# A change to a kernel

A Trainium2 kernel in Tile. Each change is traced through the code before it is run; then its result is given, and at the end why.

## The inputs

From the reference program:

~~~python
D_MODEL = 1024
BATCH = 1
SEQ = 512
DEPTH = 1
GRID_W = 64
CTX_LEN = 256
N_Q_HEADS = 8
N_KV_HEADS = 2
HEAD_DIM = 64
GROUP = N_Q_HEADS // N_KV_HEADS
ATTN_DIM = N_Q_HEADS * HEAD_DIM
KV_DIM = N_KV_HEADS * HEAD_DIM
CONV_DIM = D_MODEL - ATTN_DIM
MIX_DIM = ATTN_DIM + CONV_DIM
CONV_K = 3
OFF_K = ATTN_DIM
OFF_V = OFF_K + KV_DIM
OFF_B = OFF_V + KV_DIM
OFF_C = OFF_B + CONV_DIM
OFF_U = OFF_C + CONV_DIM
MIX_IN_DIM = OFF_U + CONV_DIM
D_FF = 2816
N_MOD = 9
ROPE_THETA = 10000.0
Q_BLOCK = 128
ATTN_SCALE = HEAD_DIM ** -0.5
EPS = 1e-6
D_MIX = D_MODEL
RET_HEADS = 4
RET_WIDTH = D_MIX // 2
RET_DK = RET_WIDTH // RET_HEADS
RET_DV = RET_WIDTH // RET_HEADS
GLA_HEADS = 4
GLA_WIDTH = D_MIX - RET_WIDTH
GLA_DV = GLA_WIDTH // GLA_HEADS
GLA_DK = GLA_DV // 2
GLA_RANK = 16
GLA_GATE_NORM = 16.0
CHUNK = 64
ROPE_BASE = 10000.0
N_KEYS = 128
N_EXPERTS = N_KEYS * N_KEYS
PEER_HEADS = 8
PEER_TOPK = 16
PEER_DQ = 256
PEER_BLOCK = 128
N_MOD_2 = 6
IN_COLS = sum(IN_SIZES)
def setup_inputs(seed=0):
    out = dict(first_inputs(seed))
    for name, value in second_inputs(seed + 1).items():
        if name != "x":
            out[name + "_2"] = value
    return out
def setup_inputs(seed=0):
    import zlib
    import numpy as np
    out = dict(_drawn_inputs(seed))
    spreads = {}
    factors = {'norm_ffn1': 4.836,
     'q_norm': 8.0,
     'k_norm': 8.0,
     'attn_out_norm': 3.888,
     'conv_out_norm': 3.896,
     'norm_ffn2': 5.283,
     'norm1_w_2': 5.11,
     'norm2_w_2': 4.561,
     'gla_gk_bias_f_2': 7.121,
     'gla_gk_bias_b_2': 7.716,
     'norm_f_w_2': 2.837}
    for name, (base, spread) in spreads.items():
        noise = np.random.default_rng([zlib.crc32(name.encode()), seed]).standard_normal(out[name].shape)
        drawn = base * np.exp(spread * noise) if base else spread * noise
        out[name] = __import__('jax').numpy.asarray(drawn.astype(out[name].dtype))
    for name, factor in factors.items():
        out[name] = (out[name] * factor).astype(out[name].dtype)
    return out
~~~

## The kernel

This version passes the check below. Parts that the changes do not touch are left out, as marked.

~~~python
from contextlib import ExitStack
import numpy as np
import concourse.bass as bass
import concourse.tile as tile
from concourse import mybir
F32 = mybir.dt.float32
F16 = mybir.dt.float16
U32 = mybir.dt.uint32
I32 = mybir.dt.int32
AF = mybir.ActivationFunctionType
ALU = mybir.AluOpType
AX = mybir.AxisListType.X
MUL, ADD, SUB = ALU.mult, ALU.add, ALU.subtract
P = 128
D = 1024
KT = 8
T = 512
NT = 4
TC = 256
DFF = 2816
NJ = 22
EPS = 1e-6
NEG = -3.0e38
WS = 64.0
AS = 0.125
US = 4.0
GS = 16.0
GPAT = "DPDP"
# ... lines 29 to 48 left out
    def rope(nf):
        inv = (f(10000.0) ** (-np.arange(nf, dtype=f) / f(nf))).astype(f)
        ang = np.concatenate([row[:, None] * inv, col[:, None] * inv], 1).astype(f)
        return [a.reshape(NT, P, 2 * nf).transpose(1, 0, 2).reshape(P, -1).astype(f) for a in (np.cos(ang), np.sin(ang))]
# ... lines 53 to 62 left out
class Rot:
    def __init__(self, items):
        self.items, self.i = items, 0
    def __call__(self):
        r = self.items[self.i % len(self.items)]
        self.i += 1
        return r
def shp(ap, shape):
    if len(shape) == 1:
        return ap
    names = "abcde"[:len(shape)]
    return ap.rearrange(f"p ({' '.join(names)}) -> p {' '.join(names)}", **dict(zip(names, shape)))
class Buf:
    def __init__(self, ap, off, n):
        self.ap, self.off, self.n = ap, off, n
    def f(self, *shape, at=0):
        n = int(np.prod(shape))
        assert at + n <= self.n
        return shp(self.ap[:, at:at + n], shape)
    def h(self, *shape, at=0):
        n = int(np.prod(shape))
        assert at % 2 == 0 and n % 2 == 0 and at + n <= 2 * self.n
        return shp(self.ap[:, at // 2:(at + n) // 2].bitcast(F16), shape)
    def u(self, *shape, at=0):
        n = int(np.prod(shape))
        return shp(self.ap[:, at:at + n].bitcast(U32), shape)
NARENA = 51900
def build(tc, A, cst, coff, out, stop=None, dbg=None):
# ... lines 91 to 93 left out
    sb = es.enter_context(tc.tile_pool(name="sb", bufs=1))
    psp = es.enter_context(tc.tile_pool(name="psp", bufs=1, space=bass.MemoryType.PSUM))
    drp = es.enter_context(tc.tile_pool(name="drp", bufs=1, space=bass.MemoryType.DRAM))
    es.enter_context(tc.manual_schedule())
    es.enter_context(nc.allow_non_contiguous_dma(reason="strided weight tiles"))
    V, S, G, PE, SP = nc.vector, nc.scalar, nc.gpsimd, nc.tensor, nc.sync
    arena = sb.tile([P, NARENA], F32, name="arena")
    holes = [(0, NARENA)]
    def al(n, top=False):
        n = -(-n // 8) * 8
        for i in (range(len(holes) - 1, -1, -1) if top else range(len(holes))):
            o, m = holes[i]
            if m >= n:
                if top:
                    holes[i] = (o, m - n)
                    b = Buf(arena[:, o + m - n:o + m], o + m - n, n)
                else:
                    holes[i] = (o + n, m - n)
                    b = Buf(arena[:, o:o + n], o, n)
                if holes[i][1] == 0:
                    holes.pop(i)
                return b
        raise MemoryError(f"arena: {n} wanted, {holes}")
    def fr(*bs):
        for b in bs:
            holes.append((b.off, b.n))
        holes.sort()
        i = 0
        while i + 1 < len(holes):
            if holes[i][0] + holes[i][1] == holes[i + 1][0]:
                holes[i] = (holes[i][0], holes[i][1] + holes[i + 1][1])
                holes.pop(i + 1)
            else:
                i += 1
    def room(n):
        return any(m >= n for _, m in holes)
    banks = [psp.tile([P, 512], F32, name=f"bank{i}") for i in range(8)]
    def checkpoint(name, ap):
        if dbg is not None and name in dbg:
            n = ap.shape[1:]
            o = dbg[name][:ap.shape[0], :int(np.prod(n))]
            if len(n) > 1:
                o = shp(o, tuple(n))
            G.dma_start(o, ap)
        if stop == name:
            raise Stop
    def mm(o, l, r, start=True, stop=True):
        PE.matmul(o, l, r, start=start, stop=stop)
    def tr(o, i):
        PE.transpose(o, i, (ident if i.dtype == F32 else ident16)[:i.shape[0], :i.shape[0]])
    def mm3(o, ws, xs, first=True, last=True):
        n = len(ws)
        for k in range(n):
            (wh, wl), (xh, xl) = ws[k], xs[k]
            mm(o, wh, xh, first and k == 0, False)
            mm(o, wh, xl, False, False)
            mm(o, wl, xh, False, last and k == n - 1)
    def act(o, i, f=AF.Copy, **kw):
        S.activation(o, i, f, **kw)
    flip = [0]
    def copy(o, i):
        flip[0] ^= 1
        if flip[0]:
            act(o, i)
        else:
            V.tensor_copy(o, i)
    def stt(o, a, s, b, op0, op1):
        V.scalar_tensor_tensor(o, a, s, b, op0=op0, op1=op1)
    def tt(o, a, b, op, e=None):
        (e or V).tensor_tensor(o, a, b, op=op)
    def tsc(o, a, s, op, s2=None, op2=None, e=None):
        if op2 is None:
            (e or V).tensor_scalar(o, a, s, None, op0=op)
        else:
            (e or V).tensor_scalar(o, a, s, s2, op0=op, op1=op2)
    W4 = {k: v[0] for k, v in A.items() if len(v.shape) == 4}
    W = {k: (v[0] if len(v.shape) == 3 and v.shape[0] == 1 else v) for k, v in A.items()}
    def cdma(o, key, eng=None):
        a, n = coff[key]
        (eng or S).dma_start(o, cst[:, a:a + n])
    NSTG, NRAW, NSPL = 2, 2, 5
    stg_free = [al(2048) for _ in range(NSTG)]
    raw_free = [al(2048) for _ in range(NRAW)]
    spl_free = [al(2048) for _ in range(NSPL)]
    q_load, q_raw, q_split = [], [], []
    staged, ready = {}, {}
    def pump_load():
        while q_load and stg_free:
            key, fn = q_load.pop(0)
            staged[key] = stg_free.pop(0)
            fn(staged[key])
            q_split.append(key)
        while q_raw and raw_free:
            key, fn = q_raw.pop(0)
            staged[key] = raw_free.pop(0)
            fn(staged[key])
    info = {}
    def pump_split(n=99):
        pump_load()
        while q_split and spl_free and n > 0:
            key = q_split.pop(0)
            b, s = staged.pop(key), spl_free.pop(0)
            m, sc_ = info[key]
            hi, lo = s.h(m), s.h(m, at=s.n)
            for c in range(0, m, 1024):
                e = min(c + 1024, m)
                act(hi[:, c:e], b.f(m)[:, c:e], scale=sc_)
                stt(lo[:, c:e], b.f(m)[:, c:e], sc_, hi[:, c:e], MUL, SUB)
            ready[key] = s
            stg_free.append(b)
            pump_load()
            n -= 1
    def need(key):
        while key not in ready:
            before = len(ready)
            pump_split(1)
            assert len(ready) > before, (key, q_split[:3], len(spl_free), len(stg_free), list(staged))
        return ready[key]
    def need_raw(key):
        pump_load()
        return staged[key]
    def done_raw(key):
        raw_free.append(staged.pop(key))
        pump_load()
    def done(key):
        spl_free.append(ready.pop(key))
    def ring(lst, n, size=2048):
        while len(lst) > n:
            fr(lst.pop())
        while len(lst) < n:
            lst.append(al(size))
    def wload(key, w, r0, nk, c0, ncol, raw=False, scale=WS):
        src = w[r0:r0 + nk * P, c0:c0 + ncol].rearrange("(k p) c -> p k c", p=P)
        info[key] = (nk * ncol, scale)
        (q_raw if raw else q_load).append((key, lambda b: SP.dma_start(b.f(nk, ncol), src)))
    def wk(b, nk, ncol, c0, n=P):
        h, l = b.h(nk, ncol), b.h(nk, ncol, at=2048)
        return [(h[:, k, c0:c0 + n], l[:, k, c0:c0 + n]) for k in range(nk)]
    small = lambda n: al(n).f(n)
    ident, ones, iota = small(P), small(P), small(P)
    ident16 = al(64).h(P)
    vec, mods, mods2, sc, eps, mcol = small(256), small(144), small(96), small(32), small(8)[:, 0:1], small(64)
    rst = al(768).f(768)
    tmpb = [al(512) for _ in range(3)]
    tmps = [b.f(512) for b in tmpb]
    tmp = Rot(tmps)
    m3 = mods.rearrange("p (n j) -> p n j", j=2)
    m23 = mods2.rearrange("p (n j) -> p n j", j=2)
    mcv = mcol.rearrange("p (a k) -> p a k", k=8)
# ... lines 243 to 245 left out
    vi, r = {}, [0, 0]
    def vrow(t, name, ap, n):
        S.dma_start(rows[t][r[t]:r[t] + n, :], ap)
        vi[name] = 128 * t + r[t]
        r[t] += n
# ... lines 251 to 261 left out
    b_xt, b_ct = al(4096), al(2048)
    xtok, ctok = b_xt.f(NT, D), b_ct.f(2, D)
    SP.dma_start(xtok, A["x"][0].rearrange("(a p) d -> p a d", p=P))
    SP.dma_start(ctok, A["ctx"][0].rearrange("(a p) d -> p a d", p=P))
    vrow(1, "b_mod", r8b(A["b_mod_2"]), 48)
    vrow(1, "final_norm", r8(A["final_norm"]), 8)
    vrow(1, "norm1", r8b(A["norm1_w_2"]), 8)
# ... lines 269 to 280 left out
    cols = lambda name, n: vec[:, vi[name]:vi[name] + n]
    scv = sc.rearrange("p (k j) -> p k j", j=4)
    act(sc.rearrange("p (k j) -> p j k", j=4), vec[:, 0:32].rearrange("p (j k) -> p j k", j=4), AF.Silu)
    for n in range(8):
        wload(("ada", n), W["w_ada"], 0, KT, 256 * n, 256, raw=True)
    rest = [("ada", n) for n in range(8, 36)] + [("mod", n) for n in range(24)]
    moditems = list(rest)
    def put_mod():
        if rest:
            kind, n = rest.pop(0)
            wload((kind, n), W["w_ada"] if kind == "ada" else W["w_mod_2"], 0, KT, 256 * n, 256, raw=True)
    for ch in range(11):
        for g in range(2):
            wload(("f1", ch, g), W["w_ffn1_in"], 0, KT, DFF * g + 256 * ch, 256)
            put_mod()
    for n in range(8):
        for hh in range(2):
            wload(("f1o", n, hh), W["w_ffn1_out"], 11 * P * hh, 11, P * n, P)
            put_mod()
            put_mod()
    b_x, b_c = al(4096), al(2048)
    xT, cT = b_x.f(KT, T), b_c.f(KT, TC)
    pump_load()
    bk = Rot(banks)
    for k in range(KT):
        b = bk()
        for a in range(NT):
            tr(b[:, P * a:P * a + P], xtok[:, a, P * k:P * k + P])
        copy(xT[:, k, :], b)
    for k in range(0, KT, 2):
        b = bk()
        for kk in range(2):
            for a in range(2):
                tr(b[:, 256 * kk + P * a:256 * kk + P * a + P], ctok[:, a, P * (k + kk):P * (k + kk) + P])
        copy(cT[:, k:k + 2, :], b.rearrange("p (a b) -> p a b", a=2))
    fr(b_xt, b_ct)
    checkpoint("xT", b_x.f(4096))
    def mods_pe(key, dst, bias, pair, b, b2):
        w = need_raw(key).f(KT, 256)
        for k in range(KT):
            mm(b[0:2, 0:256], scv[:, k, 2 * pair:2 * pair + 2], w[:, k, :], k == 0, k == KT - 1)
        done_raw(key)
        t = tmp()
        act(t[0:2, 0:256], b[0:2, 0:256])
        n0 = key[1] * 2
        for q in range(2):
            tr(b2[:, 2 * q:2 * q + 2], t[0:2, P * q:P * q + P])
        V.tensor_tensor(dst[:, n0:n0 + 2, :], b2[:, 0:4].rearrange("p (n j) -> p n j", j=2),
                        vec[:, bias + n0:bias + n0 + 2].unsqueeze(2).to_broadcast([P, 2, 2]), op=ADD)
    for n in range(8):
        mods_pe(("ada", n), m3, vi["b_ada"], 0, banks[n % 4], banks[4 + n % 4])
    checkpoint("mods01", mods[:, 0:32])
    macc = Rot([rst[:, 0:256], rst[:, 256:512], rst[:, 512:768]])
    def mods_dve(key, bank):
        kind, n = key
        ada = kind == "ada"
        both = n < 20 if ada else n < 8
        pair = 0 if ada else 1
        w = need_raw(key).f(KT, 256)
        accs = []
        for j in range(2 if both else 1):
            acc = macc()
            cl = lambda k: scv[:, k, 2 * pair + j:2 * pair + j + 1]
            tsc(acc, w[:, 0, :], cl(0), MUL)
            for k in range(1, KT):
                stt(acc, w[:, k, :], cl(k), acc, MUL, ADD)
            accs.append(acc)
        done_raw(key)
        return (key, accs, bank)
    def mods_fin(item):
        (kind, n), accs, bank = item
        dst, bias = (m3, vi["b_ada"]) if kind == "ada" else (m23, vi["b_mod"])
        na = len(accs)
        for j, acc in enumerate(accs):
            for q in range(2):
                tr(bank[:, 256 * j + P * q:256 * j + P * q + P], acc[:, P * q:P * q + P])
        d = dst[:, 2 * n:2 * n + 2, 0:na]
        V.tensor_reduce(d.rearrange("p n j -> p j n"), bank[:, 0:256 * na].rearrange("p (j n c) -> p j n c", j=na, n=2),
                        axis=AX, op=ADD)
        tt(d, d, vec[:, bias + 2 * n:bias + 2 * n + 2].unsqueeze(2).to_broadcast([P, 2, na]), ADD)
    pend = []
    def mhook(i):
        if pend:
            mods_fin(pend.pop(0))
        if moditems and moditems[0] in staged:
            pend.append(mods_dve(moditems.pop(0), banks[6 + (i & 1)]))
    def sumsq(srcs, bank, N):
        acc = tmps[0][:, :N]
        act(acc, srcs[0], AF.Square)
        for i, s_ in enumerate(srcs[1:]):
            q = tmps[1 + i % 2][:, :N]
            act(q, s_, AF.Square)
            tt(acc, acc, q, ADD)
        mm(bank[:, :N], ones, acc)
    def rstd(bank, N, n, o):
        act(o, bank[:, :N], AF.Sqrt, bias=eps, scale=1.0 / n)
        V.reciprocal(o, o)
    def split(src, hi, lo, add=0.0):
        if isinstance(add, float):
            act(hi, src)
            tt(lo, src, hi, SUB)
        else:
            act(hi, src, AF.Identity, bias=add)
            stt(lo, src, add, hi, ADD, SUB)
    def norm_mod(src, N, bank, r_, g, m, i_sh, i_sc, j, dst, mc):
        sumsq([src[:, k, :] for k in range(KT)], bank, N)
        rstd(bank, N, D, r_)
        stt(mcv[:, mc, :], m[:, 8 * i_sc:8 * i_sc + 8, j], 1.0, cols(g, 8), ADD, MUL)
        for k in range(KT):
            t = tmp()[:, :N]
            stt(t, src[:, k, :], mcv[:, mc, k:k + 1], r_, MUL, MUL)
            split(t, dst[0][:, k, :], dst[1][:, k, :], m[:, 8 * i_sh + k, j:j + 1])
    def hpair(b, n):
        return b.h(KT, n), b.h(KT, n, at=KT * n)
    hk = lambda h, a=None, b=None: [(h[0][:, k, a:b], h[1][:, k, a:b]) for k in range(h[0].shape[1])]
    b_h, b_hc = al(4096), al(2048)
    hx, hc = hpair(b_h, T), hpair(b_hc, TC)
    norm_mod(xT, T, banks[6], rst[:, 0:512], "norm_ffn1", m3, 0, 1, 0, hx, 0)
    norm_mod(cT, TC, banks[7], rst[:, 512:768], "norm_ffn1", m3, 0, 1, 1, hc, 1)
    checkpoint("h1", hx[0])
    checkpoint("h1l", hx[1])
    def ffn(tag, ctx, hook):
        N = 768 if ctx else 512
        acts = [al(N) for _ in range(NJ)]
        sets = Rot([(banks[0], banks[1], banks[2]), (banks[3], banks[4], banks[5])])
        X, C = hk(hx), (hk(hc) if ctx else None)
        for j in range(NJ):
            ch, jj = divmod(j, 2)
            b0, b1, b2 = sets()
            for g, b in ((0, b0), (1, b1)):
                w = wk(need((tag, ch, g)), KT, 256, P * jj)
                mm3(b, w, X)
                if ctx:
                    mm3(b2[:, 256 * g:256 * g + 256], w, C)
                if jj == 1:
                    done((tag, ch, g))
            a = acts[j]
            ah, al_ = a.h(N), a.h(N, at=N)
            t1 = tmp()
            act(t1, b0, AF.Silu, scale=1.0 / WS)
            stt(t1, b1, AS / WS, t1, MUL, MUL)
            split(t1, ah[:, 0:512], al_[:, 0:512])
            if ctx:
                t2 = tmp()[:, 0:256]
                act(t2, b2[:, 0:256], AF.Silu, scale=1.0 / WS)
                stt(t2, b2[:, 256:512], AS / WS, t2, MUL, MUL)
                split(t2, ah[:, 512:768], al_[:, 512:768])
            hook(2 * j)
            pump_split(1)
            hook(2 * j + 1)
            pump_split(1)
        return acts
    def ffn_out(tag, acts, ctx, gx, gc, hook):
        N = 768 if ctx else 512
        sets = Rot([(banks[0], banks[1]), (banks[2], banks[3])])
        A_ = [(a.h(N), a.h(N, at=N)) for a in acts]
        for n in range(KT):
            b0, b1 = sets()
            for hh in range(2):
                w = wk(need((tag, n, hh)), 11, P, 0)
                aa = A_[11 * hh:11 * hh + 11]
                mm3(b0, w, [(h[:, 0:512], l[:, 0:512]) for h, l in aa], hh == 0, hh == 1)
                if ctx:
                    mm3(b1[:, 0:256], w, [(h[:, 512:768], l[:, 512:768]) for h, l in aa], hh == 0, hh == 1)
                done((tag, n, hh))
                hook(2 * n + hh)
                if hh == 0:
                    pump_split(1)
                hook(2 * n + hh)
            stt(xT[:, n, :], b0, gx[:, n:n + 1], xT[:, n, :], MUL, ADD)
            if ctx:
                stt(cT[:, n, :], b1[:, 0:256], gc[:, n:n + 1], cT[:, n, :], MUL, ADD)
            pump_split(1)
        fr(*acts)
    acts = ffn("f1", True, mhook)
    for ch in range(9):
        wload(("mix", ch), W["w_mix_in"], 0, KT, 256 * ch, 256)
    for n in range(4):
        wload(("mixo", n), W["w_mix_out"], 0, KT, 256 * n, 256)
    for ch in range(11):
# ... lines 461 to 463 left out
        for hh in range(2):
            wload(("f2o", n, hh), W["w_ffn2_out"], 11 * P * hh, 11, P * n, P)
    wload(("inc", "lr"), W["w_in_2"], 0, KT, 3584, 32)
    for ch in (2, 3, 4, 5, 9, 10, 11):
        wload(("inc", ch), W["w_in_2"], 0, KT, 256 * ch, 256)
    for ch in (0, 1, 2, 3, 4, 5, 6, 7, "lr", 8, 9, 10, 11, 12, 13):
# ... lines 470 to 477 left out
    HG = 0.5 / (WS * AS)
    tsc(mcv[:, 2:4, :], m3[:, 16:24, :].rearrange("p k j -> p j k"), HG, MUL)
    ffn_out("f1o", acts, True, mcv[:, 2, :], mcv[:, 3, :], mhook)
    while moditems or pend:
        mhook(0)
        mhook(1)
    checkpoint("modsx", m3[:, :, 0])
    checkpoint("mods2", m23[:, :, 0])
# ... lines 486 to 488 left out
    norm_mod(cT, TC, banks[7], rst[:, 512:768], "norm_mix", m3, 3, 4, 1, hc, 1)
    norm_mod(xT, T, banks[6], rst[:, 0:512], "norm_mix", m3, 3, 4, 0, hx, 0)
# ... lines 491 to 496 left out
    IW = 1.0 / WS
    hxk, hck = hk(hx), hk(hc)
    def tokmm(o, h, tt_, w):
        xs = [(a[:, P * tt_:P * tt_ + P], b[:, P * tt_:P * tt_ + P]) for a, b in h]
        mm3(o, xs, w)
    def put_v(st, src):
        vs = src.rearrange("p (g d) -> p g d", g=2)
        act(v2[:, st, :, 1, :], vs, scale=IW)
        stt(v2[:, st, :, 0, :], vs, IW, v2[:, st, :, 1, :], MUL, SUB)
        G.tensor_copy(v2[:, st, :, 2, :], v2[:, st, :, 0, :])
# ... lines 507 to 512 left out
        b, b2 = banks[2 + 2 * (a % 2)], banks[3 + 2 * (a % 2)]
# ... lines 514 to 519 left out
    for ch in range(3):
# ... lines 521 to 528 left out
    bk = Rot([banks[6], banks[7], banks[0], banks[1]])
    for ch in range(3, 9):
# ... lines 531 to 549 left out
    cdma(b_rp.f(128, at=128), "sin1")
# ... lines 551 to 555 left out
    G.tensor_tensor(sq, allqk, allqk, op=MUL)
    V.tensor_reduce(ss, sq, axis=AX, op=ADD)
    act(ss, ss, AF.Sqrt, bias=eps, scale=1.0 / 64)
# ... lines 559 to 581 left out
    for o, n, src in ((0, 2, kct), (2, NT, rof[:, :, 8:10, :])):
# ... lines 583 to 588 left out
    bk = Rot(banks)
# ... lines 590 to 611 left out
        s_ = spair()
# ... lines 613 to 615 left out
        for j, (c0, c1) in enumerate(((0, 512), (512, 768))):
# ... lines 617 to 620 left out
        for j, (c0, c1) in enumerate(((0, 512), (512, 768))):
            act(p[:, c0:c1], s_[j][:, 0:c1 - c0], AF.Exp, bias=n[:, 2:3], accum_out=sums[:, a, h, j:j + 1])
        return p
    def ptrans(h, a, p):
        if a == 0:
            pT[h] = b_pt[h % 2].h(6, 2, T)
        for c in range(2):
            b = ptr()
            for i in range(3):
                tr(b[:, P * i:P * i + P], p[:, P * (3 * c + i):P * (3 * c + i) + P])
            src = b[:, 0:384].rearrange("p (s t) -> p s t", s=3)
            hi = pT[h][:, 3 * c:3 * c + 3, 0, P * a:P * a + P]
            act(hi, src)
            tt(pT[h][:, 3 * c:3 * c + 3, 1, P * a:P * a + P], src, hi, SUB)
    def pv(h):
        g, e = h // 4, h % 2
        b = banks[7]
        for st in range(6):
            lh = v2[:, st, g, 1:3] if e == 0 else v2[:, st, g, 0:2]
            lh = lh.rearrange("p a d -> p (a d)")
            for i in range(2):
                mm(b, lh, pT[h][:, st, i, :], st == 0 and i == 0, st == 5 and i == 1)
        t = tmp()
        m0, x0 = 64 * e, 64 * (1 - e)
        act(t[m0:m0 + 64, :], b[x0:x0 + 64, :])
        tt(oT[m0:m0 + 64, h // 2, :], b[m0:m0 + 64, :], t[m0:m0 + 64, :], ADD)
    prev = None
# ... lines 648 to 653 left out
        prev = (*u, p)
# ... lines 655 to 671 left out
        t, t2 = tmp(), tmp()
# ... lines 673 to 678 left out
    for i, (src, g, bank) in enumerate(((gb, "conv_out", banks[6]), (oT, "attn_out", banks[7]))):
        sumsq([src[:, k, :] for k in range(4)], bank, T)
        rstd(bank, T, 512, rst[:, 0:512])
# ... lines 682 to 687 left out
    tsc(mcv[:, 2, :], m3[:, 40:48, 0], IW, MUL)
    def proj_add(tag, gate, src, hook=lambda n: None):
        bk = Rot(banks[0:4])
        for n in range(4):
            w = need((tag, n))
            for q in range(2):
                b = bk()
                mm3(b, wk(w, KT, 256, P * q), src)
                nn = 2 * n + q
                stt(xT[:, nn, :], b, gate[:, nn:nn + 1], xT[:, nn, :], MUL, ADD)
            done((tag, n))
            pump_split(1)
            hook(n)
# ... lines 701 to 703 left out
    acts = ffn("f2", False, lambda i: None)
    tsc(mcv[:, 2, :], m3[:, 64:72, 0], HG, MUL)
    ffn_out("f2o", acts, False, mcv[:, 2, :], None, lambda i: None)
    checkpoint("x3", b_x.f(4096))
    sumsq([xT[:, k, :] for k in range(KT)], banks[6], T)
    rstd(banks[6], T, D, rst[:, 0:512])
# ... lines 710 to 714 left out
    DK = b_lg.f(8, 8, at=32)
# ... lines 716 to 737 left out
    TM = b_T.f(6 * P)
# ... lines 739 to 743 left out
    GU = b_gu.f(512)
# ... lines 745 to 750 left out
    SR = lambda d, c: bSR[d, c].f(4, P)
    SG = lambda d, c: bSG[d, c].f(2, 256)
    for b in bSG.values():
        G.memset(b.f(512), 0.0)
    def log_decay(h, nt, la, w):
        b_l = al(P)
        L_ = b_l.f(P)
# ... lines 758 to 760 left out
        t1, t2 = tmps[0], tmps[1]
# ... lines 762 to 777 left out
    IN2 = {"rq": (0, 2), "rk": (2, 2), "rv": (4, 2), "rg": (6, 2), "gq": (8, 1), "gk": (9, 1), "gv": (10, 2), "gg": (12, 2)}
    def tokproj(tag, name, h, nt, evac):
        c, n = IN2[name]
        ws = [wk(need((tag, c + i)), KT, 256, 0, 256) for i in range(n)]
        bk = Rot(banks[0:4])
        for a in range(nt):
            b = bk()
            for i in range(n):
                tokmm(b[:, 256 * i:256 * i + 256], h, a, ws[i])
            evac(a, b[:, 0:256 * n])
        for i in range(n):
            done((tag, c + i))
    b_ct, b_c, b_hc = al(2048), al(2048), al(2048)
    ctok, cT, hc = b_ct.f(2, D), b_c.f(KT, TC), hpair(b_hc, TC)
    S.dma_start(ctok, A["ctx_2"][0].rearrange("(a p) d -> p a d", p=P))
    bk = Rot(banks)
    for k in range(0, KT, 2):
        b = bk()
        for kk in range(2):
# ... lines 797 to 802 left out
    RKS = 128.0 ** -0.5
# ... lines 804 to 814 left out
    for d in range(2):
# ... lines 816 to 822 left out
        copy(SR(d, 0 if d == 0 else 3), banks[d].rearrange("p (h v) -> p h v", h=4))
    def diag(d, c, src):
        for a in range(2):
            copy(SG(d, c)[64 * a:64 * a + 64, :, P * a:P * a + P], src[64 * a:64 * a + 64, :, P * a:P * a + P])
# ... lines 827 to 853 left out
    cdma(b_r2.f(256, at=256), "sin2")
    for b_ in (b_rq, b_rk):
        x_ = b_.f(NT, 4, 2, 64)
# ... lines 857 to 867 left out
        x_ = b_.f(NT, 512)
# ... lines 869 to 889 left out
    M = b_M.f(4, P)
    Q = b_Q.f(2, 4, P)
# ... lines 892 to 925 left out
        e, s_ = (t.rearrange("p (h v) -> p h v", h=4) for t in (ef, sf))
        ov = o.rearrange("p (h v) -> p h v", h=4)
        act(s_, ov, AF.Square)
        V.tensor_reduce(st, s_, axis=AX, op=ADD)
        act(st, st, AF.Sqrt, bias=eps, scale=1.0 / P)
# ... lines 931 to 1018 left out
    X = [b.f(2, 2, P) for b in b_X[:2]]
# ... lines 1020 to 1023 left out
        cs = slice(P * c, P * c + P)
# ... lines 1025 to 1060 left out
    b_h = al(4096)
    hx = hpair(b_h, T)
# ... lines 1063 to 1068 left out
        for hh in range(2):
# ... lines 1070 to 1079 left out
    NE, GE = P, 8
    NGR = NE // GE
    ring(spl_free, 2)
    ring(raw_free, 0)
# ... lines 1084 to 1089 left out
    def dn_load():
        e = se[0]
        if e < NE:
            SP.dma_start(b_dn[e % 2].f(D), W["peer_down_2"][P * e:P * e + P, :])
            se[0] += 1
# ... lines 1095 to 1109 left out
    def s_mm():
        e = se[2]
        se[2] += 1
        dt_ = b_DT[e % 2]
        dh, dl = dt_.h(KT, P), dt_.h(KT, P, at=1024)
        b = sbk()
        mm3(b[:, 0:ND], [(dh[:, k], dl[:, k]) for k in range(KT)], Xd)
        sg[e] = al(ND, top=True)
        act(sg[e].f(ND), b[:, 0:ND], AF.Gelu, scale=IW)
    def s_step():
        s_tr()
        s_mm()
    for _ in range(2):
        dn_load()
    NV = NT * 8 * 2 * 16
    b_V, b_I, b_TS, b_PO = al(NV), al(NV), al(NV // 2), al(NV // 2)
    Vt, It = b_V.f(NT, 8, 32), b_I.u(NT, 8, 32)
    TS, PO = b_TS.f(NT, 8, 16), b_PO.u(NT, 8, 16)
# ... lines 1128 to 1131 left out
    def top16(v, i, x):
        V.max(v[:, 0:8], x)
        V.max_index(i[:, 0:8], v[:, 0:8], x)
        V.match_replace(x, v[:, 0:8], x, NEG)
        V.max(v[:, 8:16], x)
        V.max_index(i[:, 8:16], v[:, 8:16], x)
    bgq, cands = [], []
    def bg(n):
        for _ in range(min(n, len(bgq))):
            bgq.pop(0)()
    def second(h, a, cd):
        top16(TS[:, a, h], PO[:, a, h], cd)
    def first(h, a, sv):
        for i in range(2):
            top16(Vt[:, a, h, 16 * i:16 * i + 16], It[:, a, h, 16 * i:16 * i + 16], sv[:, i])
        cd = cr()
        tt(cd.f(16, 16), Vt[:, a, h, 0:16].unsqueeze(2).to_broadcast([P, 16, 16]),
           Vt[:, a, h, 16:32].unsqueeze(1).to_broadcast([P, 16, 16]), ADD, G)
        cands.append((h, a, cd.f(256)))
        if len(cands) > 1:
            second(*cands.pop(0))
# ... lines 1153 to 1165 left out
        for aa in range(2):
# ... lines 1167 to 1230 left out
    gscr = drp.tile([NB, P, P, 32], F32, name="gscr")
# ... lines 1232 to 1235 left out
    def gates_out(b, nb, q):
        Gs = b_Gs[nb % 2].f(P, 32)
        act(Gs[:, :, 4 * q:4 * q + 4], b.rearrange("p (t i) -> p i t", t=4))
        if q == 7:
            SP.dma_start(gscr[nb], Gs)
    def gates(a, hook):
        hkT = b_hkT.f(2, 3, P)[:, a % 2]
        for q in range(32):
# ... lines 1244 to 1262 left out
    def ghook(q):
        if q % 8 == 3 and se[2] < 25:
            s_step()
        if q % 4 == 1:
            pump_split(1)
# ... lines 1268 to 1287 left out
        acc, ac = b_acc.f(D), b_ac.f(P)
        ix = b_ix.ap[:, 0:P].bitcast(I32)
        nr = len(b_row)
        def issue(n):
            if n < 2 * P:
                G.indirect_dma_start(out=b_row[n % nr].f(D), out_offset=None,
                                     in_=W["peer_down_2" if n < P else "peer_up_2"],
                                     in_offset=bass.IndirectOffsetOnAxis(ap=ix[:, n % P:n % P + 1], axis=0))
# ... lines 1296 to 1310 left out
    def step(g, n=1):
        for _ in range(n):
            if next(g, 1):
                return
    b_Gt = [al(4 * ND) for _ in range(2)]
    wt = {}
    def load_gates(gr, hf):
        if gr < NGR:
            SP.dma_start(b_Gt[hf].f(NB, 4, 32),
                         gscr[:, :, GE * gr + 4 * hf:GE * gr + 4 * hf + 4, :].rearrange("b p i t -> p b i t"))
    def w_prep(e):
        if e >= NE:
            return
        gt = b_Gt[e // 4 % 2].f(NB, 4, 32)[:, :, e % 4, :]
        t = tmp()[:, 0:ND]
        stt(t.rearrange("p (b t) -> p b t", t=32), sg[e].f(NB, 32), GS, gt, MUL, MUL)
        wt[e] = (sg[e].h(ND), sg[e].h(ND, at=ND))
        split(t, *wt[e])
        if e % 4 == 3:
            load_gates(e // GE + 1, e // 4 % 2)
# ... lines 1331 to 1365 left out
    for _ in range(2 * P):
# ... lines 1367 to 1394 left out
_INS = ["x", "c", "ctx", "c_ctx", "w_ada", "b_ada", "norm_ffn1", "w_ffn1_in", "w_ffn1_out", "norm_mix", "w_mix_in",
# ... lines 1396 to 1399 left out
def kernel(**inputs):
# ... lines 1401 to 1404 left out
    for name in _INS:
        a = np.ascontiguousarray(inputs[name])
        arrays[f"in_{name}_dram"] = a
        args[name] = nc.dram_tensor(f"in_{name}_dram", a.shape, mybir.dt.from_np(a.dtype), kind="ExternalInput").ap()
    cst, coff = constants()
    arrays["const_dram"] = cst
    cst_ap = nc.dram_tensor("const_dram", cst.shape, F32, kind="ExternalInput").ap()
    out = nc.dram_tensor("out_0_dram", (1, T, D), F32, kind="ExternalOutput").ap()
# ... lines 1413 to 1417 left out
~~~

## The check

Each version is built for the chip and then run in the instruction-level simulator with its race detector on. The run must end, and the outputs must be finite and agree with the reference within bounds. A version can fail by a data race, a semaphore race, a deadlock, NaN or inf, wrong values, a read of memory that it has not written, or a refusal by the build. The simulator fills memory that was never written with NaN and refuses most reads of bytes that still belong to an earlier tile. Tile gives a tile its slot at its first write; tiles of one tag take their slots in the order in which the code first writes them, while other ready work may be reordered; a deadlock over slots is found when the kernel is built. The race detector takes semaphore waits and drains, with what follows from them, as order. Queue order serves between TensorE's matmuls and transposes, except in the row-tile case below; on another engine it does not order a compute instruction's write after an earlier compute instruction's read, whatever the distance. It also counts as data races, when nothing orders them, two engines on one PSUM bank and 32-partition quadrant, reads included; two matmuls from different row tiles of one tiling mode into one bank and quadrant; and two Pool instructions in which different Q7 cores both read or both write the same 16 partitions, the cores being counted from each operand's start partition. A wait on an engine's compute instruction covers its earlier compute instructions. Most reads of SBUF or PSUM bytes last written under another tensor's name are refused, padding included.

## Change 1, to the kernel above

~~~diff
--- before.py
+++ after.py
@@ -171,9 +171,9 @@
     def cdma(o, key, eng=None):
         a, n = coff[key]
         (eng or S).dma_start(o, cst[:, a:a + n])
-    NSTG, NRAW, NSPL = 2, 2, 5
+    NSTG, NSPL = 2, 5
     stg_free = [al(2048) for _ in range(NSTG)]
-    raw_free = [al(2048) for _ in range(NRAW)]
+    raw_free = []
     spl_free = [al(2048) for _ in range(NSPL)]
     q_load, q_raw, q_split = [], [], []
     staged, ready = {}, {}
@@ -183,6 +183,7 @@
             staged[key] = stg_free.pop(0)
             fn(staged[key])
             q_split.append(key)
+    def pump_raw():
         while q_raw and raw_free:
             key, fn = q_raw.pop(0)
             staged[key] = raw_free.pop(0)
@@ -210,11 +211,11 @@
             assert len(ready) > before, (key, q_split[:3], len(spl_free), len(stg_free), list(staged))
         return ready[key]
     def need_raw(key):
-        pump_load()
+        pump_raw()
         return staged[key]
     def done_raw(key):
         raw_free.append(staged.pop(key))
-        pump_load()
+        pump_raw()
     def done(key):
         spl_free.append(ready.pop(key))
     def ring(lst, n, size=2048):
@@ -222,10 +223,14 @@
             fr(lst.pop())
         while len(lst) < n:
             lst.append(al(size))
-    def wload(key, w, r0, nk, c0, ncol, raw=False, scale=WS):
+    def wload(key, w, r0, nk, c0, ncol, scale=WS):
         src = w[r0:r0 + nk * P, c0:c0 + ncol].rearrange("(k p) c -> p k c", p=P)
         info[key] = (nk * ncol, scale)
-        (q_raw if raw else q_load).append((key, lambda b: SP.dma_start(b.f(nk, ncol), src)))
+        q_load.append((key, lambda b: SP.dma_start(b.f(nk, ncol), src)))
+    def rload(key, eng):
+        kind, c, h = key
+        src = W["w_ada" if kind == "ada" else "w_mod_2"][512 * h:512 * h + 512, 512 * c:512 * c + 512]
+        q_raw.append((key, lambda b: eng.dma_start(b.f(4, 512), src.rearrange("(k p) c -> p k c", p=P))))
     def wk(b, nk, ncol, c0, n=P):
         h, l = b.h(nk, ncol), b.h(nk, ncol, at=2048)
         return [(h[:, k, c0:c0 + n], l[:, k, c0:c0 + n]) for k in range(nk)]
@@ -261,8 +266,22 @@
     vrow(0, "norm_ffn2", r8b(A["norm_ffn2"]), 8)
     b_xt, b_ct = al(4096), al(2048)
     xtok, ctok = b_xt.f(NT, D), b_ct.f(2, D)
-    SP.dma_start(xtok, A["x"][0].rearrange("(a p) d -> p a d", p=P))
-    SP.dma_start(ctok, A["ctx"][0].rearrange("(a p) d -> p a d", p=P))
+    for hh in range(2):
+        SP.dma_start(xtok[:, 2 * hh:2 * hh + 2], A["x"][0, 256 * hh:256 * hh + 256].rearrange("(a p) d -> p a d", p=P))
+    for ch in range(11):
+        for g in range(2):
+            wload(("f1", ch, g), W["w_ffn1_in"], 0, KT, DFF * g + 256 * ch, 256)
+    for n in range(8):
+        for hh in range(2):
+            wload(("f1o", n, hh), W["w_ffn1_out"], 11 * P * hh, 11, P * n, P)
+    ring(raw_free, 8)
+    for c in (2, 0, 1, 3):
+        if c == 3:
+            pump_load()
+            SP.dma_start(ctok, A["ctx"][0].rearrange("(a p) d -> p a d", p=P))
+        for h in range(2):
+            rload(("ada", c, h), SP)
+        pump_raw()
     vrow(1, "b_mod", r8b(A["b_mod_2"]), 48)
     vrow(1, "final_norm", r8(A["final_norm"]), 8)
     vrow(1, "norm1", r8b(A["norm1_w_2"]), 8)
@@ -281,100 +300,19 @@
     cols = lambda name, n: vec[:, vi[name]:vi[name] + n]
     scv = sc.rearrange("p (k j) -> p k j", j=4)
     act(sc.rearrange("p (k j) -> p j k", j=4), vec[:, 0:32].rearrange("p (j k) -> p j k", j=4), AF.Silu)
-    for n in range(8):
-        wload(("ada", n), W["w_ada"], 0, KT, 256 * n, 256, raw=True)
-    rest = [("ada", n) for n in range(8, 36)] + [("mod", n) for n in range(24)]
-    moditems = list(rest)
-    def put_mod():
-        if rest:
-            kind, n = rest.pop(0)
-            wload((kind, n), W["w_ada"] if kind == "ada" else W["w_mod_2"], 0, KT, 256 * n, 256, raw=True)
-    for ch in range(11):
-        for g in range(2):
-            wload(("f1", ch, g), W["w_ffn1_in"], 0, KT, DFF * g + 256 * ch, 256)
-            put_mod()
-    for n in range(8):
-        for hh in range(2):
-            wload(("f1o", n, hh), W["w_ffn1_out"], 11 * P * hh, 11, P * n, P)
-            put_mod()
-            put_mod()
-    b_x, b_c = al(4096), al(2048)
-    xT, cT = b_x.f(KT, T), b_c.f(KT, TC)
-    pump_load()
-    bk = Rot(banks)
-    for k in range(KT):
-        b = bk()
-        for a in range(NT):
-            tr(b[:, P * a:P * a + P], xtok[:, a, P * k:P * k + P])
-        copy(xT[:, k, :], b)
-    for k in range(0, KT, 2):
-        b = bk()
-        for kk in range(2):
-            for a in range(2):
-                tr(b[:, 256 * kk + P * a:256 * kk + P * a + P], ctok[:, a, P * (k + kk):P * (k + kk) + P])
-        copy(cT[:, k:k + 2, :], b.rearrange("p (a b) -> p a b", a=2))
-    fr(b_xt, b_ct)
-    checkpoint("xT", b_x.f(4096))
-    def mods_pe(key, dst, bias, pair, b, b2):
-        w = need_raw(key).f(KT, 256)
-        for k in range(KT):
-            mm(b[0:2, 0:256], scv[:, k, 2 * pair:2 * pair + 2], w[:, k, :], k == 0, k == KT - 1)
-        done_raw(key)
-        t = tmp()
-        act(t[0:2, 0:256], b[0:2, 0:256])
-        n0 = key[1] * 2
-        for q in range(2):
-            tr(b2[:, 2 * q:2 * q + 2], t[0:2, P * q:P * q + P])
-        V.tensor_tensor(dst[:, n0:n0 + 2, :], b2[:, 0:4].rearrange("p (n j) -> p n j", j=2),
-                        vec[:, bias + n0:bias + n0 + 2].unsqueeze(2).to_broadcast([P, 2, 2]), op=ADD)
-    for n in range(8):
-        mods_pe(("ada", n), m3, vi["b_ada"], 0, banks[n % 4], banks[4 + n % 4])
-    checkpoint("mods01", mods[:, 0:32])
-    macc = Rot([rst[:, 0:256], rst[:, 256:512], rst[:, 512:768]])
-    def mods_dve(key, bank):
-        kind, n = key
-        ada = kind == "ada"
-        both = n < 20 if ada else n < 8
-        pair = 0 if ada else 1
-        w = need_raw(key).f(KT, 256)
-        accs = []
-        for j in range(2 if both else 1):
-            acc = macc()
-            cl = lambda k: scv[:, k, 2 * pair + j:2 * pair + j + 1]
-            tsc(acc, w[:, 0, :], cl(0), MUL)
-            for k in range(1, KT):
-                stt(acc, w[:, k, :], cl(k), acc, MUL, ADD)
-            accs.append(acc)
-        done_raw(key)
-        return (key, accs, bank)
-    def mods_fin(item):
-        (kind, n), accs, bank = item
-        dst, bias = (m3, vi["b_ada"]) if kind == "ada" else (m23, vi["b_mod"])
-        na = len(accs)
-        for j, acc in enumerate(accs):
-            for q in range(2):
-                tr(bank[:, 256 * j + P * q:256 * j + P * q + P], acc[:, P * q:P * q + P])
-        d = dst[:, 2 * n:2 * n + 2, 0:na]
-        V.tensor_reduce(d.rearrange("p n j -> p j n"), bank[:, 0:256 * na].rearrange("p (j n c) -> p j n c", j=na, n=2),
-                        axis=AX, op=ADD)
-        tt(d, d, vec[:, bias + 2 * n:bias + 2 * n + 2].unsqueeze(2).to_broadcast([P, 2, na]), ADD)
-    pend = []
-    def mhook(i):
-        if pend:
-            mods_fin(pend.pop(0))
-        if moditems and moditems[0] in staged:
-            pend.append(mods_dve(moditems.pop(0), banks[6 + (i & 1)]))
-    def sumsq(srcs, bank, N):
-        acc = tmps[0][:, :N]
-        act(acc, srcs[0], AF.Square)
-        for i, s_ in enumerate(srcs[1:]):
-            q = tmps[1 + i % 2][:, :N]
-            act(q, s_, AF.Square)
-            tt(acc, acc, q, ADD)
-        mm(bank[:, :N], ones, acc)
-    def rstd(bank, N, n, o):
-        act(o, bank[:, :N], AF.Sqrt, bias=eps, scale=1.0 / n)
-        V.reciprocal(o, o)
+    XA, XB, XC = slice(0, 256), slice(256, 512), slice(512, 768)
+    def ssq(r_, src, first):
+        if first:
+            act(r_, src, AF.Square)
+        else:
+            t = tmp()[:, :src.shape[-1]]
+            act(t, src, AF.Square)
+            tt(r_, r_, t, ADD)
+    def rstd(r_, n, bank):
+        b = bank[:, :r_.shape[-1]]
+        mm(b, ones, r_)
+        act(r_, b, AF.Sqrt, bias=eps, scale=1.0 / n)
+        V.reciprocal(r_, r_)
     def split(src, hi, lo, add=0.0):
         if isinstance(add, float):
             act(hi, src)
@@ -382,75 +320,197 @@
         else:
             act(hi, src, AF.Identity, bias=add)
             stt(lo, src, add, hi, ADD, SUB)
+    def coef(mc, g, m, i_sc, j):
+        stt(mcv[:, mc, :], m[:, 8 * i_sc:8 * i_sc + 8, j], 1.0, cols(g, 8), ADD, MUL)
+    def modnorm(src, r_, mc, m, i_sh, j, hi, lo):
+        for k in range(KT):
+            t = tmp()[:, :src.shape[-1]]
+            stt(t, src[:, k], mcv[:, mc, k:k + 1], r_, MUL, MUL)
+            split(t, hi[:, k], lo[:, k], m[:, 8 * i_sh + k, j:j + 1])
     def norm_mod(src, N, bank, r_, g, m, i_sh, i_sc, j, dst, mc):
-        sumsq([src[:, k, :] for k in range(KT)], bank, N)
-        rstd(bank, N, D, r_)
-        stt(mcv[:, mc, :], m[:, 8 * i_sc:8 * i_sc + 8, j], 1.0, cols(g, 8), ADD, MUL)
         for k in range(KT):
-            t = tmp()[:, :N]
-            stt(t, src[:, k, :], mcv[:, mc, k:k + 1], r_, MUL, MUL)
-            split(t, dst[0][:, k, :], dst[1][:, k, :], m[:, 8 * i_sh + k, j:j + 1])
+            ssq(r_, src[:, k, :], k == 0)
+        rstd(r_, D, bank)
+        coef(mc, g, m, i_sc, j)
+        modnorm(src, r_, mc, m, i_sh, j, *dst)
     def hpair(b, n):
         return b.h(KT, n), b.h(KT, n, at=KT * n)
-    hk = lambda h, a=None, b=None: [(h[0][:, k, a:b], h[1][:, k, a:b]) for k in range(h[0].shape[1])]
+    hk = lambda h, cs=slice(None): [(h[0][:, k, cs], h[1][:, k, cs]) for k in range(h[0].shape[1])]
+    b_x, b_c = al(4096), al(2048)
+    xT, cT = b_x.f(KT, T), b_c.f(KT, TC)
+    bk = Rot(banks)
+    def to_features(tok, dst):
+        for k in range(0, KT, 2):
+            b = bk()
+            for kk in range(2):
+                for a in range(2):
+                    tr(b[:, 256 * kk + P * a:256 * kk + P * a + P], tok[:, a, P * (k + kk):P * (k + kk) + P])
+            copy(dst[:, k:k + 2], b.rearrange("p (a b) -> p a b", a=2))
+    for hh, cs in ((0, XA), (1, XB)):
+        to_features(xtok[:, 2 * hh:2 * hh + 2], xT[:, :, cs])
+        for k in range(KT):
+            ssq(rst[:, cs], xT[:, k, cs], k == 0)
+    fr(b_xt)
+    checkpoint("xT", b_x.f(4096))
+    items = [("ada", c, h) for c in range(4, 18) for h in range(2)] + [("mod", c, h) for c in range(12) for h in range(2)]
+    b_m1 = al(512)
+    macc = [rst[:, 0:512], b_m1.f(512)]
+    pend = []
+    def mods_of(kind):
+        return (m3, vi["b_ada"]) if kind == "ada" else (m23, vi["b_mod"])
+    def mods_half(key):
+        kind, c, h = key
+        na = 2 if c < (10 if kind == "ada" else 4) else 1
+        w = need_raw(key).f(4, 512)
+        for j in range(na):
+            for k in range(4):
+                cl = scv[:, 4 * h + k, 2 * (kind == "mod") + j:][:, 0:1]
+                if h == 0 and k == 0:
+                    tsc(macc[j], w[:, k], cl, MUL)
+                else:
+                    stt(macc[j], w[:, k], cl, macc[j], MUL, ADD)
+        done_raw(key)
+        if h == 1:
+            pend.append((kind, c, na))
+    def mods_fin(kind, c, na):
+        m, bias = mods_of(kind)
+        d = m[:, 4 * c:4 * c + 4, 0:na]
+        for j in range(na):
+            bank = banks[6 + j]
+            for q in range(4):
+                tr(bank[:, P * q:P * q + P], macc[j][:, P * q:P * q + P])
+            V.tensor_reduce(d[:, :, j], bank.rearrange("p (n c) -> p n c", n=4), axis=AX, op=ADD)
+        tt(d, d, vec[:, bias + 4 * c:bias + 4 * c + 4].unsqueeze(2).to_broadcast([P, 4, na]), ADD)
+    def mhook():
+        if pend:
+            mods_fin(*pend.pop())
+        if items and items[0] in staged:
+            mods_half(items.pop(0))
+    b_m2 = al(1024)
+    macc = [b_m2.f(512), b_m2.f(512, at=512)]
+    for h in range(2):
+        mods_half(("ada", 2, h))
+    for n, c in enumerate((0, 1, 3)):
+        b, b2 = banks[2 * n], banks[2 * n + 1]
+        for k in range(KT):
+            mm(b[0:2], scv[:, k, 0:2], need_raw(("ada", c, k // 4)).f(4, 512)[:, k % 4], k == 0, k == KT - 1)
+        t = tmp()
+        act(t[0:2], b[0:2])
+        for q in range(4):
+            tr(b2[:, 2 * q:2 * q + 2], t[0:2, P * q:P * q + P])
+        tt(m3[:, 4 * c:4 * c + 4, :], b2[:, 0:8].rearrange("p (n j) -> p n j", j=2),
+           vec[:, vi["b_ada"] + 4 * c:vi["b_ada"] + 4 * c + 4].unsqueeze(2).to_broadcast([P, 4, 2]), ADD)
+        if n == 0:
+            mods_fin(*pend.pop())
+            for cs in (XA, XB):
+                rstd(rst[:, cs], D, banks[6])
+            to_features(ctok, cT)
+            for k in range(KT):
+                ssq(rst[:, XC], cT[:, k], k == 0)
+            fr(b_ct)
+            pump_split(2)
+        if n == 1:
+            rstd(rst[:, XC], D, banks[7])
+    fr(b_m2)
+    for c in (0, 1, 3):
+        for h in range(2):
+            done_raw(("ada", c, h))
+    ring(raw_free, 2)
+    for key in items[:36]:
+        rload(key, G)
+    pump_raw()
+    checkpoint("mods01", mods[:, 0:32])
     b_h, b_hc = al(4096), al(2048)
     hx, hc = hpair(b_h, T), hpair(b_hc, TC)
-    norm_mod(xT, T, banks[6], rst[:, 0:512], "norm_ffn1", m3, 0, 1, 0, hx, 0)
-    norm_mod(cT, TC, banks[7], rst[:, 512:768], "norm_ffn1", m3, 0, 1, 1, hc, 1)
+    coef(0, "norm_ffn1", m3, 1, 0)
+    coef(1, "norm_ffn1", m3, 1, 1)
+    for cs in (XA, XB):
+        modnorm(xT[:, :, cs], rst[:, cs], 0, m3, 0, 0, hx[0][:, :, cs], hx[1][:, :, cs])
+    modnorm(cT, rst[:, XC], 1, m3, 0, 1, *hc)
     checkpoint("h1", hx[0])
     checkpoint("h1l", hx[1])
+    macc = [rst[:, 0:512], b_m1.f(512)]
+    def kouter(jobs):
+        for k in range(KT):
+            for o, w, x in jobs:
+                (wh, wl), (xh, xl) = w[k], x[k]
+                mm(o, wh, xh, k == 0, False)
+                mm(o, wh, xl, False, False)
+                mm(o, wl, xh, False, k == KT - 1)
     def ffn(tag, ctx, hook):
         N = 768 if ctx else 512
-        acts = [al(N) for _ in range(NJ)]
+        acts = []
         sets = Rot([(banks[0], banks[1], banks[2]), (banks[3], banks[4], banks[5])])
-        X, C = hk(hx), (hk(hc) if ctx else None)
-        for j in range(NJ):
-            ch, jj = divmod(j, 2)
-            b0, b1, b2 = sets()
-            for g, b in ((0, b0), (1, b1)):
-                w = wk(need((tag, ch, g)), KT, 256, P * jj)
-                mm3(b, w, X)
+        C = hk(hc) if ctx else None
+        for ch in range(11):
+            bs = [sets(), sets()]
+            ws = [[wk(need((tag, ch, g)), KT, 256, P * jj) for g in range(2)] for jj in range(2)]
+            if ch == 0:
+                for cs in (XA, XB):
+                    kouter([(bs[jj][g][:, cs], ws[jj][g], hk(hx, cs)) for jj in range(2) for g in range(2)])
+            for jj in range(2):
+                b0, b1, b2 = bs[jj]
+                for g in range(2):
+                    if ch:
+                        mm3(bs[jj][g], ws[jj][g], hk(hx))
+                    if ctx:
+                        mm3(b2[:, 256 * g:256 * g + 256], ws[jj][g], C)
+                    if jj == 1:
+                        done((tag, ch, g))
+                acts.append(al(N))
+                a = acts[-1]
+                ah, al_ = a.h(N), a.h(N, at=N)
+                t1 = tmp()
+                act(t1, b0, AF.Silu, scale=1.0 / WS)
+                stt(t1, b1, AS / WS, t1, MUL, MUL)
+                split(t1, ah[:, 0:512], al_[:, 0:512])
                 if ctx:
-                    mm3(b2[:, 256 * g:256 * g + 256], w, C)
-                if jj == 1:
-                    done((tag, ch, g))
-            a = acts[j]
-            ah, al_ = a.h(N), a.h(N, at=N)
-            t1 = tmp()
-            act(t1, b0, AF.Silu, scale=1.0 / WS)
-            stt(t1, b1, AS / WS, t1, MUL, MUL)
-            split(t1, ah[:, 0:512], al_[:, 0:512])
-            if ctx:
-                t2 = tmp()[:, 0:256]
-                act(t2, b2[:, 0:256], AF.Silu, scale=1.0 / WS)
-                stt(t2, b2[:, 256:512], AS / WS, t2, MUL, MUL)
-                split(t2, ah[:, 512:768], al_[:, 512:768])
-            hook(2 * j)
-            pump_split(1)
-            hook(2 * j + 1)
-            pump_split(1)
+                    t2 = tmp()[:, 0:256]
+                    act(t2, b2[:, 0:256], AF.Silu, scale=1.0 / WS)
+                    stt(t2, b2[:, 256:512], AS / WS, t2, MUL, MUL)
+                    split(t2, ah[:, 512:768], al_[:, 512:768])
+                pump_split(1)
+                hook()
+                pump_split(1)
         return acts
     def ffn_out(tag, acts, ctx, gx, gc, hook):
         N = 768 if ctx else 512
         sets = Rot([(banks[0], banks[1]), (banks[2], banks[3])])
         A_ = [(a.h(N), a.h(N, at=N)) for a in acts]
-        for n in range(KT):
+        part = lambda hh, cs: [(h[:, cs], l[:, cs]) for h, l in A_[11 * hh:11 * hh + 11]]
+        X_ = slice(0, 512)
+        def evac(n, cs, b):
+            x_, g = (cT[:, n], gc) if cs is XC else (xT[:, n, cs], gx)
+            stt(x_, b, g[:, n:n + 1], x_, MUL, ADD)
+            ssq(rst[:, cs], x_, n == 0)
+        for n in range(KT - 1):
             b0, b1 = sets()
             for hh in range(2):
                 w = wk(need((tag, n, hh)), 11, P, 0)
-                aa = A_[11 * hh:11 * hh + 11]
-                mm3(b0, w, [(h[:, 0:512], l[:, 0:512]) for h, l in aa], hh == 0, hh == 1)
+                mm3(b0, w, part(hh, X_), hh == 0, hh == 1)
                 if ctx:
-                    mm3(b1[:, 0:256], w, [(h[:, 512:768], l[:, 512:768]) for h, l in aa], hh == 0, hh == 1)
+                    mm3(b1[:, 0:256], w, part(hh, XC), hh == 0, hh == 1)
                 done((tag, n, hh))
-                hook(2 * n + hh)
-                if hh == 0:
-                    pump_split(1)
-                hook(2 * n + hh)
-            stt(xT[:, n, :], b0, gx[:, n:n + 1], xT[:, n, :], MUL, ADD)
+                hook()
+                pump_split(1)
+            evac(n, X_, b0)
             if ctx:
-                stt(cT[:, n, :], b1[:, 0:256], gc[:, n:n + 1], cT[:, n, :], MUL, ADD)
+                evac(n, XC, b1[:, 0:256])
             pump_split(1)
+        n = KT - 1
+        ws = [wk(need((tag, n, hh)), 11, P, 0) for hh in range(2)]
+        prev = None
+        for i, cs in enumerate(([XC] if ctx else []) + [XA, XB]):
+            b = banks[4 + i][:, 0:256]
+            for hh in range(2):
+                mm3(b, ws[hh], part(hh, cs), hh == 0, hh == 1)
+                if hh == 0 and prev is not None:
+                    rstd(rst[:, prev], D, banks[7])
+            evac(n, cs, b)
+            prev = cs
+        rstd(rst[:, prev], D, banks[7])
+        for hh in range(2):
+            done((tag, n, hh))
         fr(*acts)
     acts = ffn("f1", True, mhook)
     for ch in range(9):
@@ -477,17 +537,25 @@
         wload(("wq", h), W["peer_w_q_2"], 0, KT, 256 * h, 256)
     HG = 0.5 / (WS * AS)
     tsc(mcv[:, 2:4, :], m3[:, 16:24, :].rearrange("p k j -> p j k"), HG, MUL)
+    while pend or items[0][2]:
+        mhook()
+    macc = [b_h.f(512), b_h.f(512, at=512)]
     ffn_out("f1o", acts, True, mcv[:, 2, :], mcv[:, 3, :], mhook)
-    while moditems or pend:
-        mhook(0)
-        mhook(1)
+    while len(items) > 16:
+        mhook()
+    ring(raw_free, 0)
+    while pend:
+        mods_fin(*pend.pop())
+    fr(b_m1)
     checkpoint("modsx", m3[:, :, 0])
-    checkpoint("mods2", m23[:, :, 0])
     checkpoint("mods2c", m23[:, 0:16, 1])
     checkpoint("x1", b_x.f(4096))
     checkpoint("c1", b_c.f(2048))
-    norm_mod(cT, TC, banks[7], rst[:, 512:768], "norm_mix", m3, 3, 4, 1, hc, 1)
-    norm_mod(xT, T, banks[6], rst[:, 0:512], "norm_mix", m3, 3, 4, 0, hx, 0)
+    coef(0, "norm_mix", m3, 4, 0)
+    coef(1, "norm_mix", m3, 4, 1)
+    modnorm(cT, rst[:, XC], 1, m3, 3, 1, *hc)
+    for cs in (XA, XB):
+        modnorm(xT[:, :, cs], rst[:, cs], 0, m3, 3, 0, hx[0][:, :, cs], hx[1][:, :, cs])
     b_qk = al(NT * 640 + 256)
     qkt = b_qk.f(NT, 10, 64)
     kct = b_qk.f(2, 2, 64, at=NT * 640)
@@ -677,8 +745,9 @@
     fr(b_cu)
     checkpoint("sc", b_gb.f(2048))
     for i, (src, g, bank) in enumerate(((gb, "conv_out", banks[6]), (oT, "attn_out", banks[7]))):
-        sumsq([src[:, k, :] for k in range(4)], bank, T)
-        rstd(bank, T, 512, rst[:, 0:512])
+        for k in range(4):
+            ssq(rst[:, 0:512], src[:, k], k == 0)
+        rstd(rst[:, 0:512], 512, bank)
         for k in range(4):
             kk = k + 4 * (1 - i)
             t = tmp()
@@ -701,12 +770,20 @@
     proj_add("mixo", mcv[:, 2, :], hxk)
     checkpoint("x2", b_x.f(4096))
     norm_mod(xT, T, banks[6], rst[:, 0:512], "norm_ffn2", m3, 6, 7, 0, hx, 0)
-    acts = ffn("f2", False, lambda i: None)
+    b_m1 = al(512)
+    macc = [b_m1.f(512)]
+    ring(raw_free, 2)
+    for key in items:
+        rload(key, G)
+    acts = ffn("f2", False, mhook)
+    while pend:
+        mods_fin(*pend.pop())
+    ring(raw_free, 0)
+    fr(b_m1)
     tsc(mcv[:, 2, :], m3[:, 64:72, 0], HG, MUL)
-    ffn_out("f2o", acts, False, mcv[:, 2, :], None, lambda i: None)
+    ffn_out("f2o", acts, False, mcv[:, 2, :], None, lambda: None)
     checkpoint("x3", b_x.f(4096))
-    sumsq([xT[:, k, :] for k in range(KT)], banks[6], T)
-    rstd(banks[6], T, D, rst[:, 0:512])
+    checkpoint("mods2", m23[:, :, 0])
     for k in range(KT):
         stt(xT[:, k, :], xT[:, k, :], col("final_norm", k), rst[:, 0:512], MUL, MUL)
     checkpoint("x4", b_x.f(4096))
@@ -1080,7 +1157,6 @@
     NE, GE = P, 8
     NGR = NE // GE
     ring(spl_free, 2)
-    ring(raw_free, 0)
     b_DT = [al(1024) for _ in range(2)]
     b_dn = [al(1024) for _ in range(2)]
     sg, se = {}, [0, 0, 0]
~~~

### Trace

1. Hunks in order.
- Raw pool: `NRAW` goes and `raw_free = []`. The raw loop leaves `pump_load` for a new `pump_raw`, called by `need_raw` and `done_raw`. `rload` loads [4 x 128, 512] pieces.
- Start: x loads in two halves, f1/f1o loads are queued early, and `ring(raw_free, 8)` takes eight 2048-word buffers for ada c = 2, 0, 1, 3.
- Helpers: `ssq`, `rstd`, `coef`, `modnorm`, `to_features`, `mods_half`, `mods_fin` and `mhook()`. Buffers are `rst`, `b_m1`, `b_m2`; banks 6 and 7 serve `mods_fin`.
- Prologue: ada c 0, 1, 3 on TensorE (banks 0 to 5), c 2 on VectorE; then `ring(raw_free, 2)` and 36 rloads on Pool.
- `ffn`: two column groups per chunk, `kouter` for chunk 0, and acts allocated one at a time.
- `ffn_out`: sums of squares go into `rst`; the last n uses banks 4 to 6, with `rstd` on bank 7.
- After f1: `macc` moves to `b_h`, the raw ring goes to 0, and `b_m1` is freed.
- Around f2: new `b_m1`, `ring(raw_free, 2)`, rloads of the remaining `items`, `ffn("f2", False, mhook)`, ring to 0.
- The final-norm sums and the late `ring(raw_free, 0)` are removed.

2. First raw batch. The loop over c = 2, 0, 1, 3 queues two keys each and calls `pump_raw()` inside the loop, so eight keys take eight buffers. `mods_half(("ada", 2, h))` finds both halves staged, and the TensorE loop finds (0, h), (1, h) and (3, h). Six explicit `done_raw` calls plus two inside `mods_half` return all eight; `ring(raw_free, 2)` then pops six. Nothing is missing here.

3. Is the modulation arithmetic intact? Column block c has 512 columns, four vec columns each: ada c 0..17 gives 72, mod c 0..11 gives 48. `c < 10` covers 40 columns and `c < 4` covers 16, equal to the old 20 x 2 and 8 x 2. `scv[:, 4 * h + k, ...][:, 0:1]` is a [P, 1] scalar. Four transposes fill one 512-word bank, and the reduction to [P, 4] sums the original partitions. For c 0, 1, 3, `b[0:2]` is [2, 512], one bank. This closes on the shapes.

4. Does `kouter` lose partial sums? XA jobs run on banks 0, 1, 3, 4, one open group per bank, and end at k = 7 before XB starts there. The Trainium skill (PSUM) says a starting matmul clears bits, not data, over the bank; the XA sums are complete, so they survive. `b2` has two successive groups in disjoint columns. Sound.

5. Space in f1. Visible totals: stg 4096, spl 10240, small buffers 3352, b_x 4096, b_c 2048, raw 4096, b_h 4096, b_hc 2048, b_m1 512, acts 22 x 768 = 16896. The sum is 51480 of 51900 words, leaving 420 words (1680 bytes).
First fit on visible allocations leaves act holes of 1536, 10240 and 5540 words. They take 2 + 13 + 7 = 22 acts. Whether `rows` takes arena words is in left-out lines 243-245, so this is tight but no refusal is shown.

6. Hook trips in f1. After the prologue, `for key in items[:36]: rload(key, G)` is followed by `pump_raw()`, so items 0 and 1 are staged. Each `done_raw` pumps the next. Twenty-two `hook()` calls use items 0 to 21.
Does `while pend or items[0][2]` end? With pend set, one trip finishes it and takes an h = 0 half; the next takes h = 1 and sets pend again. This continues through item 35, whose pend is then finished. Item 36 is ("mod", 4, 0), not staged, with h = 0, so the loop ends.
All 36 are consumed, 16 remain, and `while len(items) > 16` does not run. `ring(raw_free, 0)` finds both buffers. The early `tsc` reads m3 16:24, written by c 4 and 5 in the first hooks.

7. `ffn_out` and `rst`. `macc` used `rst[:, 0:512]` until the loop in step 6 finished. Then n = 0 starts `rst` with a Square and each later n adds. On n = 7, XC, XA and XB are evacuated in turn, and each `rstd` follows its `evac`. For f2 the same call with ctx False leaves `rst[:, 0:512]` as rstd for the final norm, so the removed sums are replaced. Tile adds the semaphores for these reuses.

8. f2 section. State: `items` = mod c 4..11 x 2 halves, 16 keys; `q_raw` empty; `staged` has no raw key. Code: `ring(raw_free, 2)`, `for key in items: rload(key, G)`, then `acts = ffn("f2", False, mhook)`.
`rload` only appends to `q_raw`. Who moves a key into `staged`? Only `pump_raw`, called by `need_raw`, by `done_raw`, and explicitly in the prologue. No explicit call stands here.

9. Could the hook or weight path start it? `mhook` tests `items and items[0] in staged`: ("mod", 4, 0) is not staged, so `mods_half` and its `need_raw` are never entered. `pump_split` and `need` call `pump_load`, which after the change has only the `q_load` loop. In the first trip, a middle one and trip 22 the hook does nothing. pend is empty, `while pend` does nothing, and `ring(raw_free, 0)` frees two unused buffers. No exception arises and no DMA is issued.

10. Consequence. mods2 columns 16 to 47 (`m23[:, 16:48, 0]`) are written only by `mods_fin` for mod c 4..11, which never runs. These are the second block's gate, the second norm's shift and scale, and the last gate. Their uses lie in left-out lines, but the weight has six parts and only the first two are produced. mods2 is a permanent `small` allocation, cut before any buffer is freed, so no earlier data lies there. The fill is NaN. Arena is one tile, so Tile has no earlier owner to complain about; a norm or gate multiply carries NaN into xT and the output.

11. Remaining places. The last `ring(raw_free, 0)` was redundant, since the list is empty. Queue order in Python stays consistent: in `ffn` and `ffn_out`, `need` holds at most two splits of five. No semaphore is handwritten, and the manual schedule keeps program order.

12. Ranking. The tight f1 arena is only possible, resting on unseen lines. The unpumped f2 raw queue is certain on every schedule: 32 modulation columns are never computed. The forecast is NaN on the way to the output; the same fault could instead be reported as a read of unwritten memory.

Verdict before the run: it produces NaN or inf (chance of passing: 3 in 100).

### Result

The version read memory that it had not written, or went out of bounds.

~~~text
RuntimeError: Attempt to read data for sbuf tensor arena_65 (id: 6) accessed memory that's uninitialized
~~~

## Trying a fix

Steps 8 to 10 found it: the uninitialized read in sbuf tensor arena_65 (id 6) is most likely of `m23[:, 16:48, 0]`, 32 columns inside `arena` that no `mods_fin` writes, since the 16 queued f2 keys are never staged. One `pump_raw()` after those rloads starts them.

~~~diff
--- before.py
+++ after.py
@@ -776,4 +776,5 @@
     for key in items:
         rload(key, G)
+    pump_raw()
     acts = ffn("f2", False, mhook)
     while pend:
~~~

The call stages mod c 4's two halves, and each `done_raw` stages the next key. Sixteen of the 22 hooks take the halves, c 11 is finished by the seventeenth, and both buffers are back before `ring(raw_free, 0)`. With one column per block only `macc[0]` and bank 6 are used, which f2 leaves alone. No allocation changes. The remaining risk is another unwritten read or a race in left-out lines. Chance of passing: 88 in 100.

The patched version passed the check.

The run confirms that one `pump_raw()` was missing and that the hooks then finish mod c 4 to 11 without a refusal; it does not show which instruction made the read, since the lines that use these columns are left out, and the patched version was not run on a chip. The patch cures the fault. It gives up no part of the change and keeps the loads spread over f2's hooks. The printed lines show no second place to mend.

## Why change 1 failed

The rule that decides the case: a consumer that tests only whether a key is staged cannot start a queue none of whose keys is staged, so something else has to fill `staged` first. Here `mhook` reaches `need_raw` and `done_raw` only after that test.

Before the change `pump_load` served both queues, so every weight split also staged raw keys where a buffer was free, and `while moditems or pend` ran until every item was finished.

By the code a chip would be harmed too: it would use whatever lay in those columns (not run).

The trace in hindsight. Steps 8 and 9 decided it: no call pumps the raw queue between the queueing of the 16 keys and f2's hooks. The cause is right, and the patched version passed with that call added.

The mode was misjudged in step 12, "The forecast is NaN on the way to the output": the simulator refused the read itself. Step 12 did name that report as the alternative; step 10's "carries NaN into xT" was likewise not reached.

The recounts hold: 52 items, 36 loaded early, 16 left; 32 missing columns; 51480 of 51900 words, with 2 + 13 + 7 acts.

Step 10's uses, and its naming of the missing parts, rest on left-out lines. Step 5's doubt about `rows` is settled for the build, which did not refuse for space.

To carry over. When a load queue gets its own pump and the consumer tests only whether a key is staged, check at every place where keys are queued with none staged that something pumps the queue before the consumer's tests run out.
